# A change to a kernel

A Trainium2 kernel in Tile. Each change is traced through the code before it is run; then its result is given, and at the end why.

## The inputs

From the reference program:

~~~python
D_MODEL = 1024
BATCH = 1
SEQ = 512
DEPTH = 1
D_BRANCH = 512
N_BRANCHES = 3
EPS = 1e-6
GMLP_CHUNK = 128
GMLP_GROUPS = 4
GMLP_GDIM = D_BRANCH // GMLP_GROUPS
GLA_HEADS = 4
GLA_DK = D_BRANCH // 2 // GLA_HEADS
GLA_DV = D_BRANCH // GLA_HEADS
GLA_GATE_RANK = 16
GLA_GATE_TAU = 16.0
GLA_CHUNK = 64
DSA_HEADS = 4
DSA_HDIM = D_BRANCH // DSA_HEADS
DSA_IDX_HEADS = 4
DSA_IDX_DIM = 64
DSA_QBLOCK = 128
DSA_TOPK_MAX = 256
N_BUCKETS = 32
MAX_DISTANCE = 128
N_GROUPS = 4
EXPERTS_PER_GROUP = 4
N_EXPERTS = N_GROUPS * EXPERTS_PER_GROUP
D_EXPERT = 256
TOPK_IN_GROUP = 2
IN_SIZES = (
    D_BRANCH, D_BRANCH,
    GLA_HEADS * GLA_DK, GLA_HEADS * GLA_DK,
    GLA_HEADS * GLA_DV, GLA_HEADS * GLA_DV,
    GLA_GATE_RANK,
    DSA_HEADS * DSA_HDIM, DSA_HEADS * DSA_HDIM, DSA_HEADS * DSA_HDIM,
    DSA_IDX_HEADS * DSA_IDX_DIM, DSA_IDX_DIM, DSA_IDX_HEADS,
    N_BRANCHES * D_MODEL,
)
N_IN = sum(IN_SIZES)
kernel_name = "hybrid_gmlp_gla_dsa_hier_moe"
~~~

The reference program's inputs, by name, type and shape:

~~~text
x: float32 [1, 512, 1024]
c: float32 [1, 1024]
w_mod: float32 [1, 1024, 6144]
b_mod: float32 [1, 6144]
g_norm1: float32 [1, 1024]
g_norm2: float32 [1, 1024]
w_in: float32 [1, 1024, 7508]
gmlp_ln_g: float32 [1, 512]
gmlp_ln_b: float32 [1, 512]
gmlp_w_s: float32 [1, 4, 128, 128]
gmlp_b_s: float32 [1, 4, 128]
gla_w_gate2: float32 [1, 16, 256]
gla_b_gate: float32 [1, 256]
gla_norm_g: float32 [1, 128]
dsa_qnorm_g: float32 [1, 128]
dsa_knorm_g: float32 [1, 128]
rel_bias: float32 [32, 4]
w_branch: float32 [1, 3, 512, 1024]
b_branch_gate: float32 [1, 3, 1024]
w_out: float32 [1, 1024, 1024]
w_group: float32 [1, 1024, 4]
b_group: float32 [1, 4]
w_router: float32 [1, 1024, 16]
b_router: float32 [1, 16]
w_exp_gate: float32 [1, 16, 1024, 256]
w_exp_up: float32 [1, 16, 1024, 256]
w_exp_down: float32 [1, 16, 256, 1024]
~~~

## The kernel

This version passes the check below. Parts that the changes do not touch are left out, as marked.

~~~python
import math
from contextlib import ExitStack
from types import SimpleNamespace
import numpy as np
import concourse.bass as bass
import concourse.tile as tile
from concourse import mybir
from concourse.bass import ds
from concourse._compat import with_exitstack
FT = mybir.dt.float32
FR = mybir.dt.float32r
I32 = mybir.dt.int32
AF = mybir.ActivationFunctionType
OP = mybir.AluOpType
AX = mybir.AxisListType
PSUM = bass.MemoryType.PSUM
DRAM = bass.MemoryType.DRAM
S = 512
D = 1024
NT = 4
EPS = 1e-6
TOPK = 128
NEG = -1e30
OFF = -3e38
TILES_T = (["sp", "iq0", "iq1"] + [f"gq{i}" for i in range(2)] + [f"gk{i}" for i in range(2)]
           + [f"au{i}" for i in range(4)] + [f"ga{i}" for i in range(24)])
COLS = {"au": 0, "av": 512, "gq": 1024, "gk": 1280, "gv": 1536, "gr": 2048, "lr": 2560, "dq": 2576,
        "dk": 3088, "dv": 3600, "iq": 4112, "ik": 4368, "iw": 4432, "ga": 4436}
TOK = [n + str(i) for n in ("gv", "gr", "av", "dq", "dk", "dv") for i in range(2)]
C_IOTA, C_TOK, C_KC, C_KT, C_KE, C_KO, C_LST = 0, 128, 132, 180, 228, 276, 324
C_END = 452
PRE = 4
HOLD_FROM, HOLD_TO, AHEAD = 26, 96, 5
MODS = (2, 1, 4, 1, 1, 2)
LV = [1, 2, 4, 8, 16, 32, 64]
START = """
# ... lines 37 to 131 left out
def bcast(ap, n, off=0, p=128):
    return bass.AP(tensor=ap.tensor, offset=ap.offset + off, ap=[[0, p], [1, n]])
class Weave:
    def __init__(self):
        self.q, self.t, self.n = [], 0, 0
    def start(self, gen, delay=0):
        self.q.append((self.t + delay, self.n, gen))
        self.n += 1
    def tick(self):
        due = sorted(e for e in self.q if e[0] <= self.t)
        self.q = [e for e in self.q if e[0] > self.t]
        for _, n, g in due:
            d = next(g, None)
            if d is not None:
                self.q.append((self.t + d, n, g))
        self.t += 1
    def drain(self):
        while self.q:
            self.tick()
@with_exitstack
def trunk(ctx: ExitStack, tc: tile.TileContext, I, out, dbg=None):
    nc = tc.nc
    dbg = dbg or {}
    def dump(name, ap):
        if name in dbg:
            nc.sync.dma_start(dbg[name], ap)
    V, A, G, T, SY = nc.vector, nc.scalar, nc.gpsimd, nc.tensor, nc.sync
    consts = ctx.enter_context(tc.tile_pool(name="consts", bufs=1))
    dram = ctx.enter_context(tc.tile_pool(name="dram", bufs=1, space=DRAM))
    pmm = ctx.enter_context(tc.tile_pool(name="pmm", bufs=3, space=PSUM))
    pms = ctx.enter_context(tc.tile_pool(name="pms", bufs=5, space=PSUM))
    sm = ctx.enter_context(tc.tile_pool(name="sm", bufs=2))
    ph1 = ExitStack()
    def pool(name, st=ph1, bufs=1, side="left"):
        return st.enter_context(tc.tile_pool(name=name, bufs=bufs, side=side, reuse_waits="tile"))
# ... lines 167 to 176 left out
    BUFS = {"Y": 2, "YB": 2, "MG": 2, "T1": 1, "T2": 1, "T3": 1, "E": 2}
    def bank(name="ms"):
        return (pmm if name == "mm" else pms).tile([128, 512], FT, name="bank_" + name)
    def sml(name="s"):
        return sp_.tile([128, 512], FT, name=name, tag="s")
    def big(tag, name, dt=FT, n=2048):
        return {"Y": mp, "YB": mp, "T1": bp, "T2": bp}.get(tag, bt_).tile([128, n], dt, name=name, tag=tag, bufs=BUFS[tag])
    def pair(tag, name):
        return [big(tag, name + x, FR).rearrange("p (k t) -> p k t", k=4) for x in "hl"]
    def mm3(o, l, r, first, last, order=((0, 0), (0, 1), (1, 0))):
        for i, (a, b) in enumerate(order):
            T.matmul(o, l[a], r[b], start=first and i == 0, stop=last and i == 2)
    def rsqrt(dst, src, scale, n):
        t = sm.tile([128, n], FT, name="rs_t", tag="rs_t", bufs=3)
        V.tensor_scalar(t, src, scale, EPS, OP.mult, OP.add)
        G.tensor_tensor(dst, t, mhalf[:, 0:n], OP.pow)
    def split(hi, lo, src, eng=None, scale=None):
        if scale is None:
            A.activation(hi, src, AF.Copy)
            (eng or V).tensor_tensor(lo, src, hi.bitcast(FT), OP.subtract)
        else:
            A.activation(hi, src, AF.Copy, scale=scale)
            V.scalar_tensor_tensor(lo, src, scale, hi.bitcast(FT), OP.mult, OP.subtract)
    ident = consts.tile([128, 128], FT, name="ident")
    pv = consts.tile([128, 66], FT, name="pv")
    A.dma_start(pv, I["pv"])
    A.dma_start(ident, I["id"])
    mhalf = consts.tile([128, 16], FT, name="mhalf")
    ones_c = consts.tile([128, 128], FR, name="ones_c")
# ... lines 206 to 212 left out
    def load_mod(dc):
        t = big(("Y", "YB")[dc % 2], "wmod").rearrange("p (k h c) -> p k h c", k=8, h=2)
        a = I["w_mod"]
        for h in range(2):
            SY.dma_start(t[:, :, h, :], bass.AP(tensor=a.tensor, offset=a.offset + dc * 128 + 1024 * h,
                                                ap=[[8 * 6144, 128], [6144, 8], [1, 128]]))
        wmr.append(t)
    def load_unit(src, k):
        raw = ws.tile([128, 1024], FT, name="raw", bufs=3)
        SY.dma_start(raw.rearrange("p (k c) -> p k c", k=k), src)
        return raw
    def split_unit(raw, k, hl=None, eng=None):
        hi, lo = hl or (ws.tile([128, 1024], FR, name="whi"), ws.tile([128, 1024], FR, name="wlo"))
        split(hi, lo, raw, eng)
        return [t.rearrange("p (k c) -> p k c", k=k) for t in (hi, lo)]
    def first_load(i):
        first_raw[i] = load_unit(I["w_t"][i].rearrange("p (k c) -> p k c", k=8), 8)
    mgt = [big("MG", f"mg_{i}", FR) for i in range(2)]
    fu = {}
    def first_hi(i):
        fu[i] = [ws.tile([128, 1024], FR, name="whi"), ws.tile([128, 1024], FR, name="wlo")] if i < 4 else [mgt[j][:, (i - 4) * 1024:(i - 3) * 1024] for j in range(2)]
        A.activation(fu[i][0], first_raw[i], AF.Copy)
    def first_lo(i, eng):
        {"V": V, "G": G}[eng].tensor_tensor(fu[i][1], first_raw[i], fu[i][0].bitcast(FT), OP.subtract)
        fu[i] = [t.rearrange("p (k c) -> p k c", k=8) for t in fu[i]]
    wmm = sml("wmm").bitcast(mybir.dt.bfloat16)[:, 0:512]
    V.memset(wmm, 0.0)
    th = sm.tile([128, 8], FT, name="c_th")
    A.activation(th, pv[:, PV_C:PV_C + 8], AF.Tanh, scale=0.5)
    c_act = consts.tile([128, 8], FT, name="c_act")
    V.scalar_tensor_tensor(th, th, 1.0, pv[:, PV_C:PV_C + 8], OP.add, OP.mult)
    V.tensor_scalar(c_act, th, 0.5, None, OP.mult)
    bsc = consts.tile([128, 8], FT, name="bsc")
    V.tensor_scalar(bsc, pv[:, PV_SC:PV_SC + 8], 1.0, None, OP.add)
    bgh = consts.tile([128, 24], FT, name="bgh")
    V.tensor_scalar(bgh, pv[:, PV_BG:PV_BG + 24], 0.5, None, OP.mult)
    gqk = consts.tile([128, 1], FT, name="gqk")
    V.tensor_tensor(gqk, pv[:, PV_Q:PV_Q + 1], pv[:, PV_K:PV_K + 1], OP.mult)
    hT = [hp.tile([128, 8, 512], FR, name="hTh"), hp.tile([128, 8, 512], FR, name="hTl")]
    xnT = [big("T1", "xnT0").rearrange("p (k t) -> p k t", k=4), big("T2", "xnT1").rearrange("p (k t) -> p k t", k=4)]
    ss = sm.tile([128, 4], FT, name="ss", bufs=1)
    rstd = sm.tile([128, 4], FT, name="rstd1", bufs=1)
    xb_ = {}
    def x_sq(ti):
        A.activation(big("E", "scr", n=1024), xts[ti], AF.Square, accum_out=ss[:, ti:ti + 1])
    def x_rstd(ti):
        rsqrt(rstd[:, ti:ti + 1], ss[:, ti:ti + 1], 1.0 / D, 1)
    def x_norm(ti):
        V.tensor_scalar(xts[ti], xts[ti], rstd[:, ti:ti + 1], None, OP.mult)
    def x_t(ti, dcs=range(7)):
        for dc in dcs:
            if dc not in xb_:
                xb_[dc] = bank("mm" if dc in (1, 2, 4) else "ms")
            T.transpose(xb_[dc][:, ti * 128:(ti + 1) * 128], xts[ti][:, dc * 128:(dc + 1) * 128], ident)
    def x_evac(dc, eng):
        b, xn = xb_.pop(dc), xnT[dc // 4][:, dc % 4]
        if eng == "A":
            A.activation(xn, b, AF.Copy)
        else:
            V.tensor_copy(xn, b)
    md_ = {}
    def mod_products(dc):
        acc = sml("macc").rearrange("p (i h c) -> p i h c", i=2, h=2)
        pg = sml("mpg").rearrange("p (i h c) -> p i h c", i=2, h=2)
        for i in range(2):
            A.activation(pg[:, i], wmr[dc][:, 6 + i], AF.Copy, scale=c_act[:, 6 + i:7 + i])
        md_[dc] = acc, pg
    def mod_sums(dc, ks):
        acc, pg = md_[dc]
        for k in ks:
            V.scalar_tensor_tensor(acc[:, k % 2], wmr[dc][:, k], c_act[:, k:k + 1], pg[:, k] if k < 2 else acc[:, k % 2], OP.mult, OP.add)
        if 5 in ks:
            V.tensor_tensor(acc[:, 0], acc[:, 0], acc[:, 1], OP.add)
    def mod_column(dc):
        md = bank()
        for h in range(2):
            T.matmul(md[:, h:h + 1], md_[dc][0][:, 0, h], ones_c[:, 0:1].bitcast(FT), start=True, stop=True)
        md_[dc] = md
    mc_, hf_ = {}, {}
    def mod_scale(dc):
        md = md_[dc]
        mc = mc_[dc] = sm.tile([128, 2], FT, name="mc", bufs=3)
        V.tensor_scalar(mc[:, 1:2], md[:, 1:2], bsc[:, dc:dc + 1], pv[:, PV_G1 + dc:PV_G1 + dc + 1], OP.add, OP.mult)
        V.tensor_scalar(mc[:, 0:1], md[:, 0:1], pv[:, PV_SH + dc:PV_SH + dc + 1], None, OP.add)
    def h_hi(dc):
        A.activation(hT[0][:, dc], xnT[dc // 4][:, dc % 4], AF.Identity, bias=mc_[dc][:, 0:1], scale=mc_[dc][:, 1:2])
    def h_full(dc):
        hf_[dc] = sml("hf")
        V.tensor_scalar(hf_[dc], xnT[dc // 4][:, dc % 4], mc_[dc][:, 1:2], mc_[dc][:, 0:1], OP.mult, OP.add)
    def h_lo(dc, eng):
        {"V": V, "G": G}[eng].tensor_tensor(hT[1][:, dc], hf_.pop(dc), hT[0][:, dc].bitcast(FT), OP.subtract)
    sb = {}
    nf = [0] * 6
    def first_c(i, dc, q):
        if i not in sb:
            sb[i] = bank("mm" if i < 3 else "ms")
        w = fu[i][q == 1]
        T.matmul(sb[i], w[:, dc] if len(w.shape) == 3 else w[:, dc * 128:dc * 128 + 128], hT[q == 2][:, dc], start=nf[i] == 0, stop=nf[i] == 23)
        nf[i] += 1
    def load_xt(ti):
        SY.dma_start(xts[ti], I["x"][ti * 128:(ti + 1) * 128])
    def warm(n):
        b = bank()
        for _ in range(n):
            T.matmul(b, wmm[:, 0:128], wmm, start=True, stop=True)
    STEPS = {"Lx": load_xt, "Lm": load_mod, "Lu": first_load, "sq": x_sq, "rs": x_rstd, "sc": x_norm, "xt": x_t, "xs": lambda dc: [x_t(ti, (dc,)) for ti in range(NT)], "xe": x_evac,
# ... lines 319 to 327 left out
    TLr = c1.tile([128, 1280], FR, name="TLr")
    mk = c1.tile([128, 768], mybir.dt.uint8, name="mk")
    masks = [mk[:, 128 * i:128 * (i + 1)] for i in range(6)]
    neg0 = c1.tile([128, 128], FT, name="neg0")
    gnb = c1.tile([128, 128], FT, name="gnb")
    relt = sm.tile([32, 4], FT, name="relt", bufs=1)
    K = SimpleNamespace()
    def load_consts():
        K.tl0 = big("E", "tl0")
        SY.dma_start(K.tl0, I["tl"])
        K.wg2 = sml("wg2")[0:32, 0:256]
        G.memset(K.wg2, 0.0)
        SY.dma_start(K.wg2[0:16], I["wg2"])
        SY.dma_start(K.wg2[16:17], I["bg2"])
        K.t5 = sml("t5")
        SY.dma_start(K.t5[0:32, :], I["t5"])
        SY.dma_start(relt, I["rel"])
        SY.dma_start(neg0, I["neg"])
        SY.dma_start(gnb, bcast(I["gnorm"], 128))
    u_d = dram.tile([4, 640], FT, name="u_d")
    m_d = dram.tile([128, 4, 640], FT, name="m_d")
    mod_d = dram.tile([2, 1024], FT, name="mod_d")
    wv = Weave()
    R = SimpleNamespace()
    sc_t = [None]
    bg = []
    def fill(n):
        for _ in range(min(n, len(bg))):
            bg.pop(0)()
# ... lines 357 to 359 left out
    def add_units(lst):
        i0 = len(units)
        units.extend(lst)
        return list(range(i0, len(units)))
# ... lines 364 to 378 left out
    def need(us):
        while us and pos_["split"] <= us[-1]:
            prefetch(us[-1] + 1, us[-1] + 3)
    rounds_per_tick = [0]
    def chunk(us, fn):
        need(us)
        wv.tick()
        fn()
        n, u = 0, us[-1] + 1
        while u < len(units) and n < 2:
            n += units[u][0] == "w"
            u += 1
        prefetch(u, u + 3)
        fill(rounds_per_tick[0])
    def job_t(name, evac, *hl):
        us = add_units([("w", I["w_t"][TILES_T.index(name)].rearrange("p (k c) -> p k c", k=8), 8) + hl])
        def run():
            b = bank("mm" if us[0] else "ms")
            for hf in range(2):
                def go(hf=hf):
                    g = usplit[us[0]]
                    for kt in range(4 * hf, 4 * hf + 4):
                        mm3(b, [x[:, kt] for x in g], [x[:, kt] for x in hT], kt == 0, kt == 7)
                chunk(us, go)
            evac(b)
        jobs.append(run)
    def job_m(name, evac, hl=None):
        i = 2 * TOK.index(name)
        us = add_units([("w", I["w_m"][i + q].rearrange("p (k c) -> p k c", k=4), 4) + ((lambda q=q: hl(q),) if hl else ()) for q in range(2)])
        def run():
            for j in range(2):
                b = bank("mm")
                for t in range(2):
                    def go(t=t):
                        g = [usplit[u] for u in us]
                        ti = 2 * j + t
                        for kt in range(8):
                            mm3(b[:, t * 256:t * 256 + 256], [x[:, kt, ti * 128:(ti + 1) * 128] for x in hT],
                                [x[:, kt % 4] for x in g[kt // 4]], kt == 0, kt == 7)
                    chunk(us, go)
                evac(b.rearrange("p (t c) -> p t c", t=2), j)
        jobs.append(run)
    def job_a(hf, kt, q, fn):
        a = I["w_mod"]
        src = bass.AP(tensor=a.tensor, offset=a.offset + kt * 6144 + 2048 + 2048 * hf + 1024 * q, ap=[[8 * 6144, 128], [1, 1024]])
        add_units([(fn, src.rearrange("p (k c) -> p k c", k=1), 1)])
    def job_f(fn):
        jobs.append(fn)
    def go_all():
        while jobs:
            jobs.pop(0)()
    def indexer():
# ... lines 431 to 434 left out
        ik = [sp_.tile([128, 512], FR, name="ik" + x, tag="s") for x in "hl"]
# ... lines 436 to 456 left out
        iw = c1.tile([128, 16], FT, name="iw")
# ... lines 458 to 460 left out
        for ti in (1, 2, 3):
            wd = 128 * (ti + 1)
            sc = c1.tile([128, wd], FT, name=f"sc{ti}")
# ... lines 464 to 479 left out
            def rnd(sc=sc, r=0):
                m8 = sm.tile([128, 8], FT, name="m8", bufs=4)
                V.max(m8, sc)
                V.match_replace(sc, m8, sc, -3e38)
                if r == TOPK // 8 - 1:
                    V.tensor_scalar(sc, sc, -3e38, NEG, OP.not_equal, OP.mult)
# ... lines 486 to 494 left out
        uz = sm.tile([4, 128], FT, name="uz", bufs=1)
# ... lines 496 to 500 left out
    st = {}
# ... lines 502 to 524 left out
    def gla():
        ghl, gv, sg, yb = st["ghl"], st["gv"], st["sg"], st["yb"]
        P = c1.tile([128, 2, 256], FT, name="P")
        heads = c1.tile([128, 2], FT, name="heads")
# ... lines 529 to 533 left out
        def pairs(AD, E, lv):
            B = LV[lv]
# ... lines 536 to 548 left out
        def diagonal(AD, pr):
            b = bank()
            for ti in range(NT):
                T.matmul(b[:, 2 * ti:2 * ti + 2], pr[:, ti * 128:(ti + 1) * 128], heads, start=True, stop=True)
            for h in range(2):
                V.tensor_tensor(t4(AD[h]), ident[:, None, :].to_broadcast([128, 4, 128]),
                                b[:, h:8:2][:, :, None].to_broadcast([128, 4, 128]), OP.mult)
        def scale_k(E, lv, half):
            halves_ = lambda a: a.rearrange("p (n u b) -> p n u b", u=2, b=(LV + [128, 256])[lv])[:, :, 0]
            G.tensor_tensor(halves_(E), halves_(E), halves_(gqk_t[:, 1, half]), OP.mult)
        def scale_q(E, lv, half):
            B = (LV + [128, 256])[lv]
            odd = lambda a: a.rearrange("p (n u b) -> p n u b", u=2, b=B)[:, :, 1]
            q = gqk_t[:, 0, half]
            if lv > 6:
                V.tensor_tensor(odd(E), odd(E), odd(q), OP.mult)
            else:
                for h in range(2):
                    p_ = slice(64 * h, 64 * h + 64)
                    V.tensor_tensor(P[p_, h].rearrange("p (n b) -> p n b", b=B), odd(E[p_]), odd(q[p_]), OP.mult)
        def decay(E, grp, hc, ti):
            b = bank()
            parts = [(0, 512, grp * 512)]
            if grp and ti % 2:
                parts = [(0, 384, 512), (384, 128, 1024)]
            for o, n, c0 in parts:
                for k in range(2):
                    T.matmul(b[:, o:o + n], ghl[:, k, ti, hc], TLr[:, c0:c0 + n], start=k == 0, stop=k == 1)
            A.activation(E[:, :, ti * 128:(ti + 1) * 128], b.rearrange("p (l t) -> p l t", l=4), AF.Exp)
        def finish(half, AD, AO1, AO2):
            yts = []
            for q in range(2):
# ... lines 581 to 591 left out
                oss = sm.tile([128, 4], FT, name="oss")
# ... lines 593 to 596 left out
                ors = sm.tile([128, 4], FT, name="ors")
# ... lines 598 to 612 left out
        for half in range(2):
            hc = slice(half * 128, half * 128 + 128)
            AD = [c1.tile([128, 512], FT, name=f"AD{q}") for q in range(2)]
            AO1 = [c1.tile([128, 512], FT, name=f"AO1{q}") for q in range(2)]
            AO2 = [c1.tile([128, 256], FT, name=f"AO2{q}") for q in range(2)]
            pr = sml("pr")
            G.tensor_tensor(pr, gqk_t[:, 1, half], gqk_t[:, 0, half], OP.mult)
            for grp in range(2):
                E = big("E", "E").rearrange("p (l t) -> p l t", l=4)
# ... lines 622 to 675 left out
    def gmlp_ln():
# ... lines 677 to 688 left out
        mv = sm.tile([128, 4, 2], FT, name="bmv", bufs=1)
        rv = sm.tile([128, 4], FT, name="lrs", bufs=1)
        for ti in range(NT):
            bs = sm.tile([128, 6], FT, name="bst")
# ... lines 693 to 724 left out
    def ev_gk1(b):
        V.tensor_copy(gqk_t[:, 1, 1], b)
        dump("gqk", gqk_t)
    job_t("gk1", ev_gk1, lambda: (lambda t: (t[:, 0:1024], t[:, 1024:2048]))(big("T3", "gk_hl", FR)))
    def f():
        st["av"] = big("YB", "av").rearrange("p (t c) -> p t c", t=4)
        st["au"] = big("YB", "au").rearrange("p (t c) -> p t c", t=4)
    job_f(f)
    def av_hl(q):
        if q == 0:
            st["av_hl"] = [big("Y", "av_hl", FR) for _ in range(2)]
        return [t[:, 1024 * q:1024 * q + 1024] for t in st["av_hl"]]
    for i in range(2):
        def ev(b, j, i=i):
            A.activation(st["av"][:, 2 * j:2 * j + 2, i * 256:(i + 1) * 256], b, AF.Copy)
# ... lines 740 to 742 left out
        def ev(b, g=g):
            A.activation(st["au"][:, g], b, AF.Copy)
# ... lines 745 to 747 left out
    def f():
        st["gv"] = big("T2", "gv").rearrange("p (t c) -> p t c", t=4)
        st["sg"] = big("T3", "sg").rearrange("p (t c) -> p t c", t=4)
        st["yb"] = pair("YB", "yb")
        V.tensor_scalar(gnb, gnb, 0.5, None, OP.mult)
    for i in range(2):
        def ev(b, j, i=i):
            A.activation(st["gv"][:, 2 * j:2 * j + 2, i * 256:(i + 1) * 256], b, AF.Copy)
# ... lines 756 to 760 left out
        def ev(b, j, i=i):
            t = sml("gth").rearrange("p (t c) -> p t c", t=2)
            A.activation(t, b, AF.Tanh, scale=0.5)
            V.scalar_tensor_tensor(t, t, 1.0, b, OP.add, OP.mult)
            for q in range(2):
                G.tensor_tensor(st["sg"][:, 2 * j:2 * j + 2, i * 256 + q * 128:i * 256 + q * 128 + 128],
                                t[:, :, q * 128:(q + 1) * 128], gnb[:, None, :].to_broadcast([128, 2, 128]), OP.mult)
# ... lines 768 to 775 left out
                def go():
                    g = usplit[us[0]]
                    c = slice(q * 128, q * 128 + 128)
                    for k in range(4):
                        mm3(b, [x[:, k, c] for x in g], [x[:, k] for x in y], k == 0, k == 3)
# ... lines 781 to 794 left out
    def branch(n):
        for i in range(4):
            for q in range(2):
                dt = 2 * i + q
                def ev(b, dt=dt):
                    t = sml("gate")
                    A.activation(t, b, AF.Tanh, scale=0.5, bias=bgh[:, 8 * n + dt:8 * n + dt + 1])
                    st["gate", n, dt] = t
                job_t(f"ga{8 * n + dt}", ev)
                if n == 2:
                    some_mods(MODS[0])
            job_up(n, i)
    def f():
        st["mg"] = [big("MG", "mg").rearrange("p (k t) -> p k t", k=4) for _ in range(2)]
    job_f(f)
    branch(0)
    def f():
        st["qT"] = big("Y", "qT").rearrange("p (h t) -> p h t", h=4)
        st["kT"] = big("Y", "kT").rearrange("p (h t) -> p h t", h=4)
    job_f(f)
    def qk_norm(qr, nm, i, j):
# ... lines 816 to 819 left out
        s4 = sm.tile([128, 4], FT, name="qss")
        r4 = sm.tile([128, 4], FT, name="qrs")
# ... lines 822 to 833 left out
        else:
            A.activation(o, pi, AF.Copy)
    def mod_unit(hf, kt, q):
        def fn(raw):
            if (kt, q) == (0, 0):
                st["acc", hf] = big("E", "acc")
            st["accn", hf] = st.get(("accn", hf), 0) + 1
            acc = st["acc", hf]
            c = slice(1024 * q, 1024 * q + 1024)
            if kt == 0:
                V.tensor_scalar(acc[:, c], raw, c_act[:, 0:1], None, OP.mult)
            else:
                V.scalar_tensor_tensor(acc[:, c], raw, c_act[:, kt:kt + 1], acc[:, c], OP.mult, OP.add)
        return fn
    def mod_rows(hf):
# ... lines 849 to 852 left out
        hl = []
        def halves(j):
            if j > 3:
                return
            c = acc[:, j * 512:j * 512 + 512]
            h = [sp_.tile([128, 512], FR, name="acc" + x, tag="s") for x in "hl"]
            A.activation(h[0], c, AF.Copy)
            G.tensor_tensor(h[1], c, h[0].bitcast(FT), OP.subtract)
            hl.append(h)
# ... lines 862 to 864 left out
        for j in range(4):
# ... lines 866 to 877 left out
            if gain:
                V.scalar_tensor_tensor(o[:, s], bm, 1.0, o[:, s], OP.add, OP.mult)
            if hf == (j < 2):
                A.dma_start(mod_d[1 - hf:2 - hf, 512 * (j % 2):512 * (j % 2) + 512], bm[0:1])
            yield 1
    def router_consts():
# ... lines 884 to 905 left out
        V.tensor_tensor(R.brb, R.brb, b[:, 0:27], OP.add)
    mods = [(hf, kt, q) for hf in (1, 0) for kt in range(8) for q in range(2)]
    def some_mods(n):
        for _ in range(min(n, len(mods))):
            m = mods.pop(0)
            job_a(*m, mod_unit(*m))
    for nm in ("dq", "dk"):
        for i in range(2):
            def ev(b, j, i=i, nm=nm):
                qr = sml("qr")
                A.activation(qr, b.rearrange("p t c -> p (t c)"), AF.Copy)
                wv.start(qk_norm(qr, nm, i, j), 1)
            job_m(f"{nm}{i}", ev)
            if (nm, i) == ("dk", 0):
                def f():
                    while not st.get("gla_done"):
                        wv.tick()
                    st["dv"] = big("T3", "dv").rearrange("p (t c) -> p t c", t=4)
                job_f(f)
            if (nm, i) == ("dk", 1):
                some_mods(MODS[1])
    for i in range(2):
        def ev(b, j, i=i):
            A.activation(st["dv"][:, 2 * j:2 * j + 2, i * 256:(i + 1) * 256], b, AF.Copy)
        job_m(f"dv{i}", ev)
        some_mods(MODS[2])
    def attend(h, ti):
# ... lines 933 to 943 left out
        L = sml("L")
        V.scalar_tensor_tensor(L[:, 0:wd], b[:, 0:wd], 128 ** -0.5, bt[:, 384 - 128 * ti:512], OP.mult, OP.add)
        mx, nm, z, rz = [sm.tile([128, 1], FT, name=n, bufs=3) for n in ("mx", "nmx", "z", "rz")]
# ... lines 947 to 956 left out
        pT = sml("pT")
        A.activation(pT[:, 0:wd], pt[:, 0:wd], AF.Copy)
        yield 1
        yb_ = st["yc_b", h]
# ... lines 961 to 963 left out
        if ti == 3:
            yc = st["yc"]
            split(yc[0][:, h], yc[1][:, h], yb_)
            if h == 3:
                st["att_done"] = True
                dump("ych", yc[0].bitcast(FT))
                dump("ycl", yc[1].bitcast(FT))
    def f():
        fill(len(bg))
        st["yc"] = [big(t, "yc", FR).rearrange("p (k t) -> p k t", k=4) for t in ("T1", "T2")]
        n = 0
        for h in range(4):
            for ti in range(NT):
                wv.start(attend(h, ti), n + (2 if ti == 0 else 3))
                n += 1
# ... lines 979 to 982 left out
            def ev(b, dt=dt):
                t = sml("gate")
                A.activation(t, b, AF.Tanh, scale=0.5, bias=bgh[:, 8 + dt:8 + dt + 1])
                st["gate", 1, dt] = t
            job_t(f"ga{8 + dt}", ev)
            some_mods(MODS[3])
        job_up(1, i)
        some_mods(MODS[4])
    RAWS = ["E"] + ["X"] * 5 + ["MG", "MG", "T1", "T2"]
    NRAW = 2 * len(RAWS) + 2
    raws, ids = {}, {}
    wset = lambda e: e if e <= EX else e - 1
    EX, GL = 6, 13
    def expert_src(e, i):
        nm, k = (("w_eg", 8), ("w_eu", 8), ("w_ed", 2))[i]
        src = I[nm][e] if isinstance(e, int) else I[nm][ds(e, 1)].rearrange("e k f -> (e k) f")
        return src.rearrange("(p k) f -> p (k f)", k=k)
    SEQ = []
    for e in range(16):
        SEQ += [(e, 0), (e, 1)] + ([(e - 1, 4), (e - 1, 5)] if e else []) + [(e, 2), (e, 3)]
    SEQ += [(15, 4), (15, 5)]
    AT = {x: j for j, x in enumerate(SEQ)}
    held = []
    def load_raw(j, hold=False, eng=SY):
        if j >= 96:
            return
        if hold:
            held.append(j)
            return
        e, i = SEQ[j]
        if e >= PRE:
            if e not in ids:
                v = R.ex_i if e == EX else R.perm[:, e - PRE:e - PRE + 1]
                ids[e] = nc.sync.value_load(v[0:1], min_val=0, max_val=15)
            e = ids[e]
        if j >= NRAW:
            raws[j] = raws[j - NRAW]
        elif j >= 2 * len(RAWS):
            raws[j] = R.ep.tile([128, 1024], FT, name="raw_p")
        elif j % 2:
            raws[j] = raws[j - 1, 1]
        else:
            t = R.rawx.tile([128, 2048], FT, name="raw_x") if RAWS[j // 2] == "X" else big(RAWS[j // 2], "raw_e")
            raws[j], raws[j, 1] = t[:, 0:1024], t[:, 1024:2048]
        hf = i // 2 if i < 4 else i - 4
        if eng is SY and HOLD_FROM <= j < HOLD_TO:
            SY.value_load(raws[j - AHEAD][0:1, 0:1].bitcast(I32))
        eng.dma_start(raws[j], expert_src(e, i % 2 if i < 4 else 2)[:, hf * 1024:hf * 1024 + 1024])
    def load_x():
        st["x1"] = [big(t, "x1").rearrange("p (t c) -> p t c", t=2) for t in ("T1", "T2")]
        for j in range(2):
            SY.dma_start(st["x1"][j], I["x"][256 * j:256 * j + 256].rearrange("(t p) d -> p t d", p=128))
    def f():
        while not st.get("att_done"):
            wv.tick()
        st["mgs"] = [[big(t, "mgs", FR).rearrange("p (k t) -> p k t", k=4) for t in r] for r in (("Y", "Y"), ("YB", "YB"))]
        wv.start(mod_rows(1), 1)
        wv.start(mod_rows(0), 11)
# ... lines 1041 to 1043 left out
    def f():
# ... lines 1045 to 1048 left out
        R.sm2 = pool("sm2", ctx, 2, side="right")
        for n, shp, dt in (("cst", [C_LST], FT), ("wrs", [8, 27], FT), ("brb", [27], FT), ("ex_i", [1], I32), ("ssp", [4, 4], FT), ("ssum", [4], FT),
                           ("rs2", [4], FT), ("LG", [4, 27], FT), ("EL", [4, 22], FT), ("MT", [2, 4, 8], FT),
                           ("mem", [4, 20], FR), ("lst", [128], FR), ("tok", [4, 4], FR), ("e16", [4, 16], FT), ("e4", [4, 4], FT), ("z", [2, 4], FT), ("nmem", [4, 20], FT), ("mcol", [2, 8], FT), ("PC", [20, 10], FT), ("PP", [8, 10], FT), ("PL", [4, 10], FT),
                           ("tw", [16, 4, 4], FR), ("twx", [4, 4], FR), ("posx", [4], FT), ("eb", [10], FT), ("perm", [12], I32), ("key", [48], FT), ("pa", [4, 20], FT),
                           ("gs", [2, 3], FT), ("posL", [4], FT), ("twL", [4, 4, 2], FR), ("nov_i", [1], I32)):
            setattr(R, n, rp.tile([128] + shp, dt, name=n))
        G.memset(R.EL, OFF)
# ... lines 1057 to 1061 left out
        R.xg = pool("xgp", wps).tile([128, 1024], FT, name="xg")
        R.rawx = pool("rawx", ctx, bufs=5, side="right")
        for j in range(4):
            load_raw(j)
    jobs.insert(len(jobs) - 1, f)
    h2_d = dram.tile([512, 1024], FT, name="h2_d")
    X1 = lambda t: st["x1"][t // 2][:, t % 2]
    xT, part = {}, [0] * 4
    def out_evac(t, c0, n, b):
        c = slice(c0, c0 + n)
        u = sml("mx1")[:, 0:n]
        V.tensor_tensor(u, b, st["mod", 0][:, c], OP.mult)
        V.tensor_tensor(X1(t)[:, c], X1(t)[:, c], u, OP.add)
        sq = sml("sq2")[:, 0:n]
        A.activation(sq, X1(t)[:, c], AF.Square, scale=1.0 / 32, accum_out=R.ssp[:, t, part[t]:part[t] + 1])
        part[t] += 1
    def x1_t(t, c0, n, eng=None):
        b = bank()
        for i in range(0, n, 128):
            T.transpose(b[:, i:i + 128], X1(t)[:, c0 + i:c0 + i + 128], ident)
        d = sml("x1T")
        if eng is None:
            A.activation(d[:, 0:n], b[:, 0:n], AF.Copy)
        else:
            eng.tensor_copy(d[:, 0:n], b[:, 0:n])
        for i in range(0, n, 128):
            xT[t, (c0 + i) // 128] = d[:, i:i + 128]
    def logits(t, ks, last=7, b=None):
        b = b or bank()
        for k in ks:
            T.matmul(b[:, 0:27], xT.pop((t, k)), R.wrs[:, k], start=k in (0, 4), stop=k in (3, 7))
        if 3 in ks:
            V.tensor_copy(R.LG[:, t], b[:, 0:27])
        elif 7 in ks:
            V.tensor_tensor(R.LG[:, t], R.LG[:, t], b[:, 0:27], OP.add)
        return b
    def norm_pre(t):
        V.tensor_reduce(R.ssum[:, t:t + 1], R.ssp[:, t, 0:3], AX.X, OP.add)
    def norm2(t):
        s = R.sm2.tile([128, 1], FT, name="ms2")
        V.scalar_tensor_tensor(s, R.ssp[:, t, 3:4], EPS, R.ssum[:, t:t + 1], OP.add, OP.add)
        G.tensor_tensor(R.rs2[:, t:t + 1], s, mhalf[:, 0:1], OP.pow)
    def norm_lg(t):
        V.scalar_tensor_tensor(R.LG[:, t], R.LG[:, t], R.rs2[:, t:t + 1], R.brb, OP.mult, OP.add)
    def h2_gain(t, c0, n):
        c = slice(c0, c0 + n)
        G.tensor_tensor(R.xg[:, c], X1(t)[:, c], st["mod", 1][:, c], OP.mult)
    def h2_rows(t, hf, mode):
        s = slice(hf * 512, hf * 512 + 512)
        s2 = slice(1024 + hf * 512, 1024 + hf * 512 + 512)
        h2 = sml("h2")
        rs, sh = R.rs2[:, t:t + 1], st["mod", 0][:, s2]
        if mode[0] == "V":
            V.scalar_tensor_tensor(h2, X1(t)[:, s], rs, st["mod", 1][:, s], OP.mult, OP.mult)
        elif mode == "A":
            A.activation(h2, X1(t)[:, s], AF.Copy, scale=rs)
            G.tensor_tensor(h2, h2, st["mod", 1][:, s], OP.mult)
        elif mode == "gA":
            A.activation(h2, R.xg[:, s], AF.Copy, scale=rs)
        if mode == "gV":
            V.scalar_tensor_tensor(h2, R.xg[:, s], rs, sh, OP.mult, OP.add)
        else:
            def end(eng=G):
                eng.tensor_tensor(h2, h2, sh, OP.add)
                SY.dma_start(h2_d[t * 128:(t + 1) * 128, s], h2)
            if mode == "VV":
                return lambda: end(V)
            end()
            return
        SY.dma_start(h2_d[t * 128:(t + 1) * 128, s], h2)
    def out_rows(t):
        SY.dma_start(out[t * 128:(t + 1) * 128], X1(t))
    def route(t0):
# ... lines 1135 to 1138 left out
        r = R.sm2.tile([128, 2, 11], FT, name="rt_g")
# ... lines 1140 to 1146 left out
        m8 = R.sm2.tile([128, 2, 8], FT, name="rt_8")
# ... lines 1148 to 1150 left out
        r2 = R.sm2.tile([128, 2, 22], FT, name="rt_r")
# ... lines 1152 to 1156 left out
    def weights():
        e16, e4, z = R.e16, R.e4, R.z
        V.tensor_tensor(e16, R.EL[:, :, 0:16], R.MT[:, 1, :, 0:1].to_broadcast([128, 4, 16]), OP.subtract)
        V.tensor_tensor(e4, R.LG[:, :, 0:4], R.MT[:, 0, :, 0:1].to_broadcast([128, 4, 4]), OP.subtract)
        A.activation(e16, e16, AF.Exp)
        A.activation(e4, e4, AF.Exp)
        V.tensor_tensor(e16, e16, R.mem[:, :, 0:16].bitcast(FT), OP.mult)
        V.tensor_reduce(z[:, 0], e16, AX.X, OP.add)
        V.tensor_reduce(z[:, 1], e4, AX.X, OP.add)
        V.tensor_tensor(z[:, 0], z[:, 0], z[:, 1], OP.mult)
        V.reciprocal(z[:, 0], z[:, 0])
        V.tensor_tensor(R.PC[:, 0:16, 5:9].rearrange("p e t -> p t e"), e16, z[:, 0, :, None].to_broadcast([128, 4, 16]), OP.mult)
# ... lines 1169 to 1184 left out
    def last_half():
        x1_t(3, 512, 256)
        h2_gain(3, 512, 256)
        yield 1
# ... lines 1189 to 1194 left out
    def out_mm(t, g, kts):
        if (t, g) not in ob:
            ob[t, g] = bank("mm")
        for kt in kts:
            mm3(ob[t, g][:, 0:256], [m[kt // 4][:, kt % 4, t * 128:(t + 1) * 128] for m in st["mgs"]],
                [x[:, kt % 4] for x in usplit[us_o[2 * g + kt // 4]]], kt == 0, kt == 7)
    def half_t(t):
        x1_t(t, 0, 512)
        yield 2
        logits(t, range(4))
    def f():
# ... lines 1206 to 1208 left out
        for t, g in seq:
            parts = {(0, 0): [[(0, k7)]], (1, 0): [[(1, k7), (0, (7,)), (1, (7,))]]}.get((t, g), [[(t, range(4))], [(t, range(4, 8))]] if g > 1 else [[(t, range(8))]])
            for part_ in parts:
                def go():
                    for t_, kts in part_:
                        out_mm(t_, g, kts)
                chunk(us_o[:2 * g + 2], go)
            for t_ in {(0, 0): (), (1, 0): (0, 1)}.get((t, g), (t,)):
                if (t_, g) == (3, 3):
                    norm_pre(3)
                out_evac(t_, 256 * g, 256, ob[t_, g][:, 0:256])
            if g == 1:
                wv.start(half_t(t), 1)
            elif g == 3 and t < 3:
                wv.start(tile_chain(t), 1)
            if (t, g) == (2, 2):
                h2_gain(3, 0, 512)
            if (t, g) == (3, 2):
                wv.start(last_half(), 1)
            for j in {(3, 1): (2,), (0, 2): (3,), (1, 2): (4,), (0, 3): (5,), (1, 3): (6,), (2, 2): (7,), (3, 2): (8,)}.get((t, g), ()):
                load_raw(2 * j)
                load_raw(2 * j + 1)
    job_f(f)
    prefetch(1, 3)
# ... lines 1233 to 1235 left out
    def busy(n):
        for _ in range(n):
            T.matmul(wb, ones_c, ones_c[:, None, :].to_broadcast([128, 4, 128]), start=True, stop=True)
    wb = bank("mm")
    lb = logits(3, (4, 5))
    busy(3)
    wv.drain()
    wps.close()
    es = ExitStack()
    gp = pool("gp", es, bufs=5)
    ep = R.ep = pool("ep", es, bufs=2)
    wfull = {}
    def w_units(w, lo="VGVGVGVGVV"):
        r = lambda i: raws[AT[w, i]].rearrange("p (k c) -> p k c", k=4) if i < 4 else raws[AT[w, i]]
        gu, dn = [], []
        wfull[w] = gu, dn
        L = [{"V": V, "G": G}[c] for c in lo]
        def gu_unit(q, i):
            if len(gu) == q:
                gu.append([gp.tile([128, 2, 512], FR, name="gu" + x) for x in "hl"])
            c = slice(i * 256, i * 256 + 256)
            j = 2 * (q // 2) + i
            split(gu[q][0][:, :, c], gu[q][1][:, :, c], r(j)[:, 2 * (q % 2):2 * (q % 2) + 2], L[2 * q + i])
            if q % 2:
                load_raw(AT[w, j] + NRAW, hold="placed" not in st)
        def dn_unit(q):
            if w == 15:
                dn.append([gp.tile([128, 2, 512], FR, name="gu" + x).rearrange("p k c -> p (k c)") for x in "hl"])
            else:
                dn.append([ep.tile([128, 1024], FR, name=f"dn{x}{q}", bufs=1) for x in "hl"])
            split(dn[q][0], dn[q][1], r(4 + q), L[8 + q])
            load_raw(AT[w, 4 + q] + NRAW)
        return [lambda q=q, i=i: gu_unit(q, i) for q in range(4) for i in range(2)] + [lambda q=q: dn_unit(q) for q in range(2)]
    oh_, X_, wsl_, idx_, XT_, act_, aT_, yb_ = {}, {}, {}, {}, {}, {}, {}, {}
    NE = 17
    def one_hot(e, po=None):
        if po is None:
            po = R.PC[:, e, 0:4] if e < PRE else R.eb[:, 0:4] if e == EX else R.posx if e == EX + 1 else R.posL if e == GL else R.PP[:, wset(e) - PRE, 0:4]
        oh = sp_.tile([128, 512], FR, name="oh", tag="s").rearrange("p (t j) -> p t j", t=4)
        V.tensor_tensor(oh, R.cst[:, None, C_IOTA:C_IOTA + 128].to_broadcast([128, 4, 128]),
                        po[:, :, None].to_broadcast([128, 4, 128]), OP.is_equal)
        oh_[e] = oh
    def slot_rows(e, b=None):
        if b is None:
            b = bank()
            for ti in range(NT):
                T.matmul(b[:, 0:4], oh_[e][:, ti], R.tok[:, ti], start=ti == 0, stop=ti == 3)
        idx = R.sm2.tile([128, 1], I32, name="idx", bufs=8)
        V.tensor_copy(idx, b[:, 0:1])
        X = st["mod", 1][:, 0:1024] if e % 2 else ep.tile([128, 1024], FT, name="X", bufs=1)
        G.indirect_dma_start(X, None, h2_d, bass.IndirectOffsetOnAxis(idx[:, 0:1], 0))
        X_[e], idx_[e] = X, idx
    def slot_w(e):
        twe = R.twx if e in (EX, EX + 1) else R.tw[:, wset(e)]
        b, oh = bank(), oh_.pop(e)
        for ti in range(NT):
            T.matmul(b[:, 0:4], oh[:, ti], twe[:, ti], start=ti == 0, stop=ti == 3)
        wsl = R.sm2.tile([128, 2], FT, name="wsl", bufs=8)
        V.tensor_copy(wsl, b[:, 1:3])
        V.tensor_tensor(wsl[:, 0:1], wsl[:, 0:1], wsl[:, 1:2], OP.add)
        wsl_[e] = wsl
        return b
    def slots(e):
        if e < GL:
            slot_rows(e, slot_w(e))
            return
        slot_rows(e)
        b, oh = bank(), oh_.pop(e)
        for ti in range(NT):
            T.matmul(b[:, 0:8], oh[:, ti], R.twL[:, ti], start=ti == 0, stop=ti == 3)
        w8 = R.sm2.tile([128, 4, 2], FT, name="w8", bufs=1)
        V.tensor_copy(w8, b[:, 0:8].rearrange("p (e i) -> p e i", e=4))
        V.tensor_tensor(w8[:, :, 0], w8[:, :, 0], w8[:, :, 1], OP.add)
        wsl_[GL] = w8
    def x_rows(e):
        if e > GL:
            XT_[e] = XT_[GL]
            return
        X = X_.pop(e)
        XT_[e] = []
        for hf in range(2):
            XT = [ep.tile([128, 4, 128], FR, name="XT" + x, bufs=3) for x in "hl"]
            b = bank()
            for k in range(4):
                T.transpose(b[:, k * 128:(k + 1) * 128], X[:, 4 * hf + k::8], ident)
            split(XT[0], XT[1], b.rearrange("p (k t) -> p k t", k=4))
            XT_[e].append(XT)
    gb = {}
    def gate_up(e, kts):
        if e not in gb:
            gb[e] = bank("mm")
        for kt in kts:
            mm3(gb[e], [x[:, kt % 4] for x in XT_[e][kt // 4]], [x[:, kt % 2] for x in wfull[wset(e)][0][kt // 2]], kt == 0, kt == 7)
    def activate(e):
        b, act = gb.pop(e), sml("act")
        A.activation(act[:, 0:256], b[:, 0:256], AF.Silu)
        if e < GL:
            V.tensor_tensor(act[:, 0:256], act[:, 0:256], b[:, 256:512], OP.mult)
        else:
            V.scalar_tensor_tensor(act[:, 0:256], act[:, 0:256], wsl_[GL][:, e - GL, 0:1], b[:, 256:512], OP.mult, OP.mult)
        act_[e] = act
    def act_t(e):
        b, act = bank(), act_.pop(e)
        for k in range(2):
            T.transpose(b[:, k * 128:(k + 1) * 128], act[:, k:256:2], ident)
        aT = [sp_.tile([128, 512], FR, name="aT", tag="s")[:, 0:256].rearrange("p (k t) -> p k t", k=2) for _ in range(2)]
        split(aT[0], aT[1], b[:, 0:256].rearrange("p (k t) -> p k t", k=2))
        aT_[e] = aT
    def down(e, js=(0, 1)):
        dn, aT = wfull[wset(e)][1], aT_[e]
        y = st["mod", 0][:, 1024 * (min(e, GL) % 2):1024 * (min(e, GL) % 2) + 1024]
        for j in js:
# ... lines 1348 to 1351 left out
            for k in range(2):
                mm3(b, [x[:, k] for x in aT], [x[:, c] for x in dn[k]], e <= GL and k == 0, (e < GL or e == NE - 1) and k == 1)
            g = st["mod", 1][:, 1024 + 512 * j:1536 + 512 * j]
            if e < GL:
                V.scalar_tensor_tensor(y[:, c], b, wsl_[e][:, 0:1], g, OP.mult, OP.mult)
            elif e == NE - 1:
                V.tensor_tensor(y[:, c], b, g, OP.mult)
        if GL <= e < NE - 1:
            return
        e = min(e, GL)
        G.indirect_dma_start(out, bass.IndirectOffsetOnAxis(idx_[e][:, 0:1], 0), y, None, compute_op=OP.add)
    U = w_units(0, "GVGVGVVGGG")
    x1_t(3, 768, 256)
    busy(3)
    norm2(3)
    st.pop("h2")()
    h2_rows(3, 0, "gV")
    out_rows(3)
    h2_gain(3, 768, 256)
    logits(3, (6, 7), b=lb)
    norm_lg(3)
    rb, cb = bank(), bank()
    def ranks(tm):
        for tj in tm:
            for ti in range(tj, 4):
                T.matmul(rb[:, ti * 20:(ti + 1) * 20], R.lst if ti == tj else ones_c, R.mem[:, tj], start=tj == ti == 0, stop=tj == 3)
            T.matmul(cb[:, 0:20], ones_c, R.mem[:, tj], start=tj == 0, stop=tj == 3)
# ... lines 1379 to 1385 left out
    busy(8)
    load_raw(18)
    def flush(n):
        for j in held[:n]:
            load_raw(j, eng=A if SEQ[j][0] < PRE else SY)
        del held[:n]
    gs, gn = R.gs[:, 0], R.gs[:, 1]
    iota = lambda n, o=0: R.cst[:, C_IOTA + o:C_IOTA + o + n]
    def hi_lo(dst, src):
        V.tensor_copy(dst[..., 0], src)
        V.tensor_tensor(dst[..., 1], src, dst[..., 0].bitcast(FT), OP.subtract)
    def lightest():
        t3 = R.sm2.tile([128, 3], FT, name="g_t", bufs=1)
        m1 = R.sm2.tile([128, 1], FT, name="g_m", bufs=1)
# ... lines 1400 to 1403 left out
        t = R.sm2.tile([128, 2, 4, 10], FT, name="pl_t", bufs=1)
        g4 = lambda g: R.PC[:, 4 * g:4 * g + 4]
        for i in range(2):
            V.tensor_scalar(t[:, i], g4(2), gs[:, 2 * i:2 * i + 1], None, OP.mult)
# ... lines 1408 to 1425 left out
    SY.value_load(idx_[1][0:1, 0:1])
    for j in range(19, NRAW):
        load_raw(j)
    V.tensor_copy(R.PC[:, :, 4], cb[:, 0:20])
    one_hot(2)
    busy(12)
    weights()
    def choose(tiles):
        t = lambda n, *k: tiles.tile([128] + list(k), FT, name=n, bufs=1)
# ... lines 1435 to 1450 left out
    def overflow():
        t = lambda n, *k: R.sm2.tile([128] + list(k), FT, name=n, bufs=1)
# ... lines 1453 to 1505 left out
    lightest()
    st["placed"] = True
    flush(9)
    U[7]()
# ... lines 1510 to 1512 left out
    DN = U[8:]
    none = [lambda: None] * 8
    for e in range(NE - 1):
        U = none if e == EX else w_units(wset(e + 1))
# ... lines 1517 to 1543 left out
                slot_w(i)
        for d in DN[:1]:
            d()
        if e < 1:
            next(ov, None)
        gate_up(e, (6, 7))
        activate(e)
        for d in DN[1:]:
            d()
        if e < NE - 2:
            U[6]()
            U[7]()
        if e < 1:
            next(ov, None)
        DN = U[8:]
    e = NE - 1
    gate_up(e, (0, 1))
    act_t(e - 1)
    for d in U[4:8]:
# ... lines 1563 to 1577 left out
    def expert(rv):
        raw = []
        for i in range(3):
            raw.append(lp.tile([128, 2048], FT, name=f"raw{i}"))
            SY.dma_start(raw[i], expert_src(rv, i))
        oh = lp.tile([128, 4, 128], FR, name="oh")
# ... lines 1584 to 1588 left out
        idx = lp.tile([128, 1], I32, name="idx")
        V.tensor_copy(idx, b[:, 0:1])
        wsl = lp.tile([128, 2], FT, name="wsl")
        V.tensor_copy(wsl, b[:, 1:3])
        V.tensor_tensor(wsl[:, 0:1], wsl[:, 0:1], wsl[:, 1:2], OP.add)
        X = lp.tile([128, 1024], FT, name="X")
        G.indirect_dma_start(X, None, h2_d, bass.IndirectOffsetOnAxis(idx[:, 0:1], 0))
        gu = [lp.tile([128, 8, 512], FR, name="gu" + x) for x in "hl"]
        dn = [lp.tile([128, 2, 1024], FR, name="dn" + x) for x in "hl"]
        XT = [lp.tile([128, 8, 128], FR, name="XT" + x) for x in "hl"]
        for i in range(2):
            c = slice(i * 256, i * 256 + 256)
            split(gu[0][:, :, c], gu[1][:, :, c], raw[i].rearrange("p (k c) -> p k c", k=8))
        split(dn[0], dn[1], raw[2].rearrange("p (k c) -> p k c", k=2))
        for hf in range(2):
            b = bank()
            for k in range(4):
                T.transpose(b[:, k * 128:(k + 1) * 128], X[:, 4 * hf + k::8], ident)
            s = slice(4 * hf, 4 * hf + 4)
            split(XT[0][:, s], XT[1][:, s], b.rearrange("p (k t) -> p k t", k=4))
        b = bank("mm")
        for kt in range(8):
            mm3(b, [x[:, kt] for x in XT], [g[:, kt] for g in gu], kt == 0, kt == 7)
        act = lp.tile([128, 256], FT, name="act")
        A.activation(act, b[:, 0:256], AF.Silu)
# ... lines 1614 to 1617 left out
        aT = [lp.tile([128, 2, 128], FR, name="aT" + x) for x in "hl"]
        split(aT[0], aT[1], b[:, 0:256].rearrange("p (k t) -> p k t", k=2))
        y = lp.tile([128, 1024], FT, name="y")
        for j in range(2):
            b = bank("mm")
            c = slice(j * 512, j * 512 + 512)
            for k in range(2):
                mm3(b, [x[:, k] for x in aT], [d_[:, k, c] for d_ in dn], k == 0, k == 1)
            V.scalar_tensor_tensor(y[:, c], b, wsl[:, 0:1], st["mod", 1][:, 1024 + 512 * j:1536 + 512 * j], OP.mult, OP.mult)
        G.indirect_dma_start(out, bass.IndirectOffsetOnAxis(idx[:, 0:1], 0), y, None, compute_op=OP.add)
# ... lines 1628 to 1631 left out
def kernel(**inputs):
    import concourse.bacc as _bacc
    from concourse.bass_utils import run_bass_kernel_spmd as _run
    arrays = {f"in_{k}_dram": v for k, v in lay_out({k: np.asarray(v) for k, v in inputs.items()}).items()}
    nc = _bacc.Bacc("TRN2", target_bir_lowering=False, num_devices=1)
    I = {k[3:-5]: nc.dram_tensor(k, v.shape, mybir.dt.from_np(v.dtype), kind="ExternalInput").ap() for k, v in arrays.items()}
    out = nc.dram_tensor("out_0_dram", (S, D), FT, kind="ExternalOutput").ap()
    with tile.TileContext(nc) as tc:
        trunk(tc, I, out)
    r = _run(nc, [arrays], core_ids=[0])
    return r.results[0]["out_0_dram"].reshape(1, S, D)
~~~

## The check

Each version is built for the chip and then run in the instruction-level simulator with its race detector on. The run must end, and the outputs must be finite and agree with the reference within bounds. A version can fail by a data race, a semaphore race, a deadlock, NaN or inf, wrong values, a read of memory that it has not written, or a refusal by the build. The simulator fills memory that was never written with NaN and refuses most reads of bytes that still belong to an earlier tile. Tile gives a tile its slot at its first write; tiles of one tag take their slots in the order in which the code first writes them, while other ready work may be reordered; a deadlock over slots is found when the kernel is built.

## Change 1, to the kernel above

~~~diff
--- before.py
+++ after.py
@@ -990,17 +990,16 @@
         some_mods(MODS[4])
     RAWS = ["E"] + ["X"] * 5 + ["MG", "MG", "T1", "T2"]
     NRAW = 2 * len(RAWS) + 2
-    raws, ids = {}, {}
+    raws, ids, duo = {}, {}, {}
     wset = lambda e: e if e <= EX else e - 1
     EX, GL = 6, 13
     def expert_src(e, i):
         nm, k = (("w_eg", 8), ("w_eu", 8), ("w_ed", 2))[i]
         src = I[nm][e] if isinstance(e, int) else I[nm][ds(e, 1)].rearrange("e k f -> (e k) f")
         return src.rearrange("(p k) f -> p (k f)", k=k)
-    SEQ = []
+    SEQ = [(0, 0), (0, 1)]
     for e in range(16):
-        SEQ += [(e, 0), (e, 1)] + ([(e - 1, 4), (e - 1, 5)] if e else []) + [(e, 2), (e, 3)]
-    SEQ += [(15, 4), (15, 5)]
+        SEQ += ([(e + 1, 0), (e + 1, 1)] if e < 15 else []) + [(e, 2), (e, 3), (e, 4), (e, 5)]
     AT = {x: j for j, x in enumerate(SEQ)}
     held = []
     def load_raw(j, hold=False, eng=SY):
@@ -1017,13 +1016,16 @@
             e = ids[e]
         if j >= NRAW:
             raws[j] = raws[j - NRAW]
-        elif j >= 2 * len(RAWS):
-            raws[j] = R.ep.tile([128, 1024], FT, name="raw_p")
+            if j % 2 == 0:
+                duo[j] = duo[j - NRAW]
         elif j % 2:
             raws[j] = raws[j - 1, 1]
         else:
-            t = R.rawx.tile([128, 2048], FT, name="raw_x") if RAWS[j // 2] == "X" else big(RAWS[j // 2], "raw_e")
+            k = RAWS[j // 2] if j < 2 * len(RAWS) else "P"
+            t = {"X": lambda: R.rawx.tile([128, 2048], FT, name="raw_x"),
+                 "P": lambda: R.ep.tile([128, 2048], FT, name="raw_p", bufs=1)}.get(k, lambda: big(k, "raw_e"))()
             raws[j], raws[j, 1] = t[:, 0:1024], t[:, 1024:2048]
+            duo[j] = t
         hf = i // 2 if i < 4 else i - 4
         if eng is SY and HOLD_FROM <= j < HOLD_TO:
             SY.value_load(raws[j - AHEAD][0:1, 0:1].bitcast(I32))
@@ -1245,17 +1247,25 @@
     gp = pool("gp", es, bufs=5)
     ep = R.ep = pool("ep", es, bufs=2)
     wfull = {}
-    def w_units(w, lo="VGVGVGVGVV"):
+    def native(w):
+        return (1,)
+    def w_units(w):
         r = lambda i: raws[AT[w, i]].rearrange("p (k c) -> p k c", k=4) if i < 4 else raws[AT[w, i]]
         gu, dn = [], []
         wfull[w] = gu, dn
-        L = [{"V": V, "G": G}[c] for c in lo]
+        nat = native(w)
         def gu_unit(q, i):
+            hf = q // 2
+            if hf in nat:
+                if i == 0:
+                    t = duo[AT[w, 2 * hf]].rearrange("p (i k c) -> p k i c", i=2, k=4)
+                    gu.append([t[:, 2 * (q % 2):2 * (q % 2) + 2]])
+                return
             if len(gu) == q:
                 gu.append([gp.tile([128, 2, 512], FR, name="gu" + x) for x in "hl"])
             c = slice(i * 256, i * 256 + 256)
-            j = 2 * (q // 2) + i
-            split(gu[q][0][:, :, c], gu[q][1][:, :, c], r(j)[:, 2 * (q % 2):2 * (q % 2) + 2], L[2 * q + i])
+            j = 2 * hf + i
+            split(gu[q][0][:, :, c], gu[q][1][:, :, c], r(j)[:, 2 * (q % 2):2 * (q % 2) + 2])
             if q % 2:
                 load_raw(AT[w, j] + NRAW, hold="placed" not in st)
         def dn_unit(q):
@@ -1263,9 +1273,17 @@
                 dn.append([gp.tile([128, 2, 512], FR, name="gu" + x).rearrange("p k c -> p (k c)") for x in "hl"])
             else:
                 dn.append([ep.tile([128, 1024], FR, name=f"dn{x}{q}", bufs=1) for x in "hl"])
-            split(dn[q][0], dn[q][1], r(4 + q), L[8 + q])
+            split(dn[q][0], dn[q][1], r(4 + q))
+        return [lambda q=q, i=i: gu_unit(q, i) for q in range(4) for i in range(2)] + [lambda q=q: dn_unit(q) for q in range(2)]
+    def used(e):
+        w = wset(e)
+        if e == EX:
+            return
+        for hf in native(w):
+            for i in range(2):
+                load_raw(AT[w, 2 * hf + i] + NRAW, hold="placed" not in st)
+        for q in range(2):
             load_raw(AT[w, 4 + q] + NRAW)
-        return [lambda q=q, i=i: gu_unit(q, i) for q in range(4) for i in range(2)] + [lambda q=q: dn_unit(q) for q in range(2)]
     oh_, X_, wsl_, idx_, XT_, act_, aT_, yb_ = {}, {}, {}, {}, {}, {}, {}, {}
     NE = 17
     def one_hot(e, po=None):
@@ -1314,18 +1332,27 @@
         X = X_.pop(e)
         XT_[e] = []
         for hf in range(2):
-            XT = [ep.tile([128, 4, 128], FR, name="XT" + x, bufs=3) for x in "hl"]
+            nat = hf in native(wset(e))
+            XT = [ep.tile([128, 4, 128], FT, name="XTf", bufs=2)] if nat else [ep.tile([128, 4, 128], FR, name="XT" + x, bufs=2) for x in "hl"]
             b = bank()
             for k in range(4):
                 T.transpose(b[:, k * 128:(k + 1) * 128], X[:, 4 * hf + k::8], ident)
-            split(XT[0], XT[1], b.rearrange("p (k t) -> p k t", k=4))
+            b = b.rearrange("p (k t) -> p k t", k=4)
+            if nat:
+                A.activation(XT[0], b, AF.Copy)
+            else:
+                split(XT[0], XT[1], b)
             XT_[e].append(XT)
     gb = {}
     def gate_up(e, kts):
         if e not in gb:
             gb[e] = bank("mm")
         for kt in kts:
-            mm3(gb[e], [x[:, kt % 4] for x in XT_[e][kt // 4]], [x[:, kt % 2] for x in wfull[wset(e)][0][kt // 2]], kt == 0, kt == 7)
+            x, w = XT_[e][kt // 4], wfull[wset(e)][0][kt // 2]
+            if len(w) == 1:
+                T.matmul(gb[e], x[0][:, kt % 4], w[0][:, kt % 2], start=kt == 0, stop=kt == 7)
+            else:
+                mm3(gb[e], [t[:, kt % 4] for t in x], [t[:, kt % 2] for t in w], kt == 0, kt == 7)
     def activate(e):
         b, act = gb.pop(e), sml("act")
         A.activation(act[:, 0:256], b[:, 0:256], AF.Silu)
@@ -1360,7 +1387,7 @@
             return
         e = min(e, GL)
         G.indirect_dma_start(out, bass.IndirectOffsetOnAxis(idx_[e][:, 0:1], 0), y, None, compute_op=OP.add)
-    U = w_units(0, "GVGVGVVGGG")
+    U = w_units(0)
     x1_t(3, 768, 256)
     busy(3)
     norm2(3)
@@ -1550,6 +1577,7 @@
         activate(e)
         for d in DN[1:]:
             d()
+        used(e)
         if e < NE - 2:
             U[6]()
             U[7]()
~~~

### Trace

1. The diff, hunk by hunk.
- `SEQ` is reordered to `(0,0),(0,1)`, then per e `(e+1,0),(e+1,1),(e,2)..(e,5)`. `duo` is added.
- `load_raw`: `raw_p` goes from [128,1024] with two slots to [128,2048] with `bufs=1`. `duo[j]` keeps the whole tile for even j.
- `w_units`: half 1 (q = 2, 3) is no longer split, and a view of the raw tile is appended instead. `lo` goes.
- `used(e)`: the reloads for half 1 and the down weights move here.
- `x_rows`: fp32 tag `XTf` with 2 slots is added, and `XTh`/`XTl` go from 3 slots to 2.
- `gate_up`: one fp32 matmul replaces `mm3` for kt 4..7.
- The call `w_units(0)` changes, and `used(e)` enters the loop.

2. `SEQ` by hand. j0,1 = (0,0),(0,1). j2..7 = (1,0),(1,1),(0,2),(0,3),(0,4),(0,5). j8..13 = (2,0),(2,1),(1,2)..(1,5). j14..19 = (3,0),(3,1),(2,2)..(2,5). j20,21 = (4,0),(4,1). j22..25 = (3,2)..(3,5). The end is (15,2)..(15,5), total 2 + 15·6 + 4 = 96, which matches `if j >= 96`.
In the old order j16..21 were (3,0),(3,1),(2,4),(2,5),(3,2),(3,3), so expert 4 first appeared at j22.

3. Pairing and `duo`. Is (w,2) always at an even j? It is at 4, 10, 16, 22, and NRAW = 2·10 + 2 = 22 is even, so `duo[j - NRAW]` exists for every even j. j = 18 gives `RAWS[9]` = "T2"; j = 20 gives "P". `R.ep` is set before `load_raw(18)`, so it exists by j = 20. Closed.

4. Native operand. `t` is [128,2048], with raw i at columns 1024·i, k at 256·k. The view `p k i c` sliced to [128,2,2,256] and indexed at kt%2 gives [128,2,256]: gate columns 0..255, up columns 256..511, as the split version placed them. The output is the 512-column bank. `busy` already passes a 3-D moving operand into `wb`, so the form is accepted. Both operands are FT and in SBUF. The accumulation mixes float32r and fp32 matmuls in one bank, with start at kt 0 and stop at kt 7; each writes fp32 to PSUM. kt 4..5 use q = 2 and kt 6..7 use q = 3: `2 * (q % 2)` gives k 0,1 and 2,3, which agrees with `kt // 2` and `kt % 2`.

5. Reload order. Could a reload be traced ahead of its last reader? In iteration e the units of w(e+1) release (e+1,0),(e+1,1) at q = 1, then `used(e)` releases (e,2)..(e,5). That is exactly `SEQ`'s order. For e = 0: (1,0)→24, (1,1)→25, then (0,2)→26, 27, 28, 29. `used` follows `gate_up(e, (6, 7))` and every `DN` unit, so all readers of the native half and the down raws precede it. At EX = 6, `used` returns; e = 7 has `wset` 6, reads the same weights, and then releases them. At e = 15, `wset` is 14 and its reloads exceed 95. Closed.

6. `value_load(raws[j - AHEAD])` for j = 26 reads `raws[21]`, and for j = 95 reads `raws[90]`. With the monotone order the key exists each time.

7. Space. `raw_p`: 2·4 KiB before, 1·8 KiB now. XT: 2·3·2 KiB = 12 KiB before; now 2·2·2 + 2·2 = 12 KiB. No growth. XT slots: one h/l pair and one `XTf` per expert, two experts deep. For e > GL the tiles of GL are reused and nothing new is written. No slot cycle shows; parts of the loop are left out.

8. Expert identity. `if e >= PRE:` with PRE = 4 leads to `v = ... R.perm[:, e - PRE:e - PRE + 1]` and `nc.sync.value_load(v[0:1], min_val=0, max_val=15)`. When is this first reached now? `for j in range(19, NRAW): load_raw(j)` covers j = 19, 20, 21 with `hold=False`. j = 19 is (2,5), static. j = 20 is (4,0): 4 >= 4, `ids` is empty, so `R.perm[0:1, 0:1]` is read at this point. Before the change, j 19..21 were (2,5),(3,2),(3,3), all static, and no load here touched `R.perm`.

9. Is `R.perm` written by then? The tile comes from `setattr(R, n, rp.tile(...))`, which writes nothing. The printed initialisation covers `R.EL`; neighbouring lines are left out. What `perm` is built from shows in its surroundings. The order of the remaining groups uses `gs`, and the `pl_t` code multiplies `R.PC` blocks by `gs`. The 10 columns of `R.PC` include column 4, the counts, written by `V.tensor_copy(R.PC[:, :, 4], cb[:, 0:20])`, and columns 5..8, written by `weights()`. Both are issued after the `range(19, NRAW)` loop. `lightest()` is called later still, followed by `st["placed"] = True` and `flush(9)`.

10. Does another mechanism hold the load? `hold="placed" not in st` exists for the reloads with j >= 22, which formerly began at expert 4, the first to need `R.perm`. `flush` sends those below PRE on A and the rest on SY. That hold fits placement happening only between this point and `flush`. The direct loop passes no hold, so j = 20 and 21 slip past it. The held ones are now 22 and 23, both expert 3, so the guard protects static loads and misses the dynamic ones.

11. Can dependency tracking repair it? A read traced before the write has no earlier writer to wait on; the later write of `perm` would at most wait for this read. The SY queue then reads bytes nothing has written. The exact line writing `R.perm` is left out (choose, lightest, overflow and the placing code partly left out), so this rests on the order of the printed inputs. Even if bytes were there, they would not yet be the permutation, and expert 4 would be loaded with another expert's gate weights.

12. Weighing. Views, reload order, keys and space close. The fault met first is the `value_load` of `R.perm` at `load_raw(20)`, ahead of the placement that produces it, on every schedule. The forecast is a read of unwritten memory. Wrong values would be the form if `perm` had some earlier initial content, and a build refusal of the unwritten read is a lesser possibility.

Verdict before the run: it reads memory that it has not written, or goes out of bounds (chance of passing: 8 in 100).

### Result

The version read memory that it had not written, or went out of bounds.

~~~text
RuntimeError: Attempt to read data for sbuf tensor perm_4926 (id: 705) accessed memory that's potentially conflicting with
  - hTl_120 (line 251, id: 22)
~~~

## Trying a fix

Steps 8 to 11 found this fault: `load_raw(20)` value-loads `R.perm` before placement. The message's perm_4926 (id 705) is that tile, whose bytes last belonged to hTl_120 (line 251, id 22). Loads 20 and 21 must join `held` until `flush(9)`; reordering `SEQ` back would undo the change.

~~~diff
--- before.py
+++ after.py
@@ -1453,5 +1453,5 @@
     SY.value_load(idx_[1][0:1, 0:1])
     for j in range(19, NRAW):
-        load_raw(j)
+        load_raw(j, hold=SEQ[j][0] >= PRE)
     V.tensor_copy(R.PC[:, :, 4], cb[:, 0:20])
     one_hot(2)
~~~

Load 19 stays direct; 20 and 21, both expert 4, now wait for `flush(9)`, where the old order first read `R.perm`. With 22 and 23 four loads are held, within nine, and `raws[21]` exists before load 26 reads it. The `raw_p` tile is merely written later. The remaining risk is the native half, which the first fault hid: mixed fp32 and float32r accumulation. That closed on paper, so a pass is likely. Chance of passing: 81 in 100.

The patched version passed the check.

The run confirms that holding loads 20 and 21 cures the fault; the patched version was not run on a chip. It gives up issuing the two loads before placement. "Four loads are held" rests on left-out calls of `U`. "Reordering `SEQ` back would undo the change" is too wide: by the code, moving only `(4, 0)` and `(4, 1)` behind `(3, 2)` and `(3, 3)` would also keep this read out of the early loop.

## Why change 1 failed

Most reads of a tile before it is written are refused; the check lists a read of memory that the version has not written among the ways to fail. In the passing kernel j = 20 and 21 were `(3, 2)` and `(3, 3)`, with static indices, and expert 4 began at 22, where `hold="placed" not in st` covered it.

By the code a chip would be harmed (not run): a stale word would be kept in `ids[4]` and could pick the wrong weights or, if nothing bounds it, an address outside the tensor.

The trace in hindsight. Steps 8 to 10 decided it, and they hold. Step 11 words one detail too strongly: it says that the bytes are ones "nothing has written", while the message names them as possibly still those of an earlier tile; what had not been written is `perm` itself. Step 9 inferred the late write of `R.perm` from its surroundings, because the writing line is left out; the message bears out that no write came before the read. The pass of the patched version closes, for the simulator only, the doubts over mixing fp32 and float32r matmuls in one bank and the operand view.

To carry over. When a load order is permuted, list which entries fall inside each fixed index range issued early, and check that none of them needs a runtime index computed later. Here the loads of each entry with `e >= PRE` except `EX` had to be issued after `R.perm` is written, whether by holding them or by keeping such entries out of `range(19, NRAW)`.
